# A change to a kernel

A Trainium2 kernel in raw Bass. Each change is traced through the code before it is run; then its result is given, and at the end why.

## The inputs

From the reference program:

~~~python
D_MODEL = 1024
BATCH = 1
SEQ = 256
DEPTH = 2
GRID_W = 64
CTX_LEN = 256
F32 = jnp.float32
EPS = 1e-6
HY_WIDTH = 256
POOL_WINDOWS = (2, 4, 8, 16)
POOL_WIDTH = 256
POOL_GROUP = POOL_WIDTH // len(POOL_WINDOWS)
MLA_HEADS = 8
QK_NOPE = 64
QK_ROPE = 32
V_DIM = 64
Q_LORA = 384
KV_LORA = 256
MLA_WIDTH = MLA_HEADS * V_DIM
D_MIX = HY_WIDTH + POOL_WIDTH + MLA_WIDTH
IN_WIDTH = 3 * HY_WIDTH + POOL_WIDTH + Q_LORA + KV_LORA + QK_ROPE
IN_SPLITS = (3 * HY_WIDTH,
             3 * HY_WIDTH + POOL_WIDTH,
             3 * HY_WIDTH + POOL_WIDTH + Q_LORA,
             3 * HY_WIDTH + POOL_WIDTH + Q_LORA + KV_LORA)
SM_SCALE = (QK_NOPE + QK_ROPE) ** -0.5
ROPE_THETA = 10000.0
Q_BLOCK = 128
SHORT_CONV = 3
FILT_EMB = 33
FILT_BANDS = (FILT_EMB - 1) // 2
FILT_HIDDEN = 64
DECAY_TARGET = 1e-2
FAST_DECAY_PCT = 0.3
SLOW_DECAY_PCT = 1.5
D_FF = 2816
N_EXPERTS = 8
TOP_K = 2
EXPERT_FF = 2816
N_DENSE = (DEPTH + 1) // 2
N_MOE = DEPTH // 2
~~~

The reference program's inputs, by name, type and shape:

~~~text
x: float32 [1, 256, 1024]
c: float32 [1, 1024]
ctx: float32 [1, 256, 1024]
c_ctx: float32 [1024]
norm1_g: float32 [2, 1024]
norm2_g: float32 [2, 1024]
w_ada: float32 [2, 1024, 6144]
b_ada: float32 [2, 6144]
w_in: float32 [2, 1024, 1696]
hy_short_w: float32 [2, 3, 768]
hy_short_b: float32 [2, 768]
filt_w1: float32 [2, 33, 64]
filt_b1: float32 [2, 64]
filt_freq1: float32 [2, 64]
filt_w2: float32 [2, 64, 64]
filt_b2: float32 [2, 64]
filt_freq2: float32 [2, 64]
filt_w3: float32 [2, 64, 512]
hy_bias: float32 [2, 256]
pool_w: float32 [2, 4, 64, 64]
pool_scale: float32 [2, 256]
q_norm_g: float32 [2, 384]
w_uq: float32 [2, 384, 768]
kv_norm_g: float32 [2, 256]
w_ukv: float32 [2, 256, 1024]
w_out: float32 [2, 1024, 1024]
ffn_wg: float32 [1, 1024, 2816]
ffn_wu: float32 [1, 1024, 2816]
ffn_wd: float32 [1, 2816, 1024]
moe_router: float32 [1, 1024, 8]
moe_wg: float32 [1, 8, 1024, 2816]
moe_wu: float32 [1, 8, 1024, 2816]
moe_wd: float32 [1, 8, 2816, 1024]
final_g: float32 [1024]
~~~

## The kernel

This version passes the check below. Parts that the changes do not touch are left out, as marked.

~~~python
import math
from contextlib import ExitStack
import concourse.bass as bass
import numpy as np
from concourse import mybir
F32 = mybir.dt.float32
F32R = mybir.dt.float32r
U32 = mybir.dt.uint32
I32 = mybir.dt.int32
ALU = mybir.AluOpType
ACT = mybir.ActivationFunctionType
AX = mybir.AxisListType
P = 128
D = 1024
L = 256
DEPTH = 2
KD = D // P
# ... lines 18 to 28 left out
HB = INB // 2
EPS = 1e-6
FF = 2816
NE = 8
FC = FF // 256
FH = 64
FE = 33
GRAN = 2048
RING = 3
FIRST_RING = 5
# ... lines 39 to 44 stand in the diff
TWO_PI_A = 6.28125
TWO_PI_B = 2 * math.pi - TWO_PI_A
ROUND = 1.5 * 2 ** 23
LAST = (NE, NE + 2, NE + 4, NE + 6)
KEPT = NE - 1
EMPTY = KEPT * CAP
PAR = {}
# ... lines 52 to 57 left out
def ffn_order():
    order = []
    for s in range(FC):
        order += [("gu", s, 0), ("gu", s, 1)]
        if s:
            order.append(("d", s - 1, 0))
    return order + [("d", FC - 1, 0)]
# ... lines 65 to 107 left out
def build(nc, io, table):
    with ExitStack() as ctx:
        def sb(name, shape, dt=F32):
            return ctx.enter_context(nc.sbuf_tensor(name, shape, dt))
        XT = sb("XT", [P, KD, 512])
# ... lines 113 to 134 left out
        expert_i = sb("expert_i", [1, COLS], I32)
# ... lines 136 to 145 left out
        PS = ctx.enter_context(nc.psum_tensor("PS", [P, 8, 512], F32))
        def sem(name):
            return ctx.enter_context(nc.semaphore(name))
        pe_done, act_done, dve_done = sem("pe_done"), sem("act_done"), sem("dve_done")
        raw_full = [sem(f"raw_full{i}") for i in range(FIRST_RING)]
        loaded = {"wide condition": (sem("wide_condition_loaded"), 16), "condition": (sem("condition_loaded"), 32), "start": (sem("start_loaded"), 64), "x": (sem("x_loaded"), 64), "route": (sem("route_tables_loaded"), 64),
                "stored": (sem("stored"), 32)}
        for l in range(DEPTH):
            loaded[f"hy {l}"] = (sem(f"hyena_tables_loaded{l}"), 32)
            loaded[f"pool {l}"] = (sem(f"pool_tables_loaded{l}"), 32)
            loaded[f"kv {l}"] = (sem(f"key_value_weights_loaded{l}"), 16)
# ... lines 157 to 163 stand in the diff
        x_yg, x_z = sem("x_y_gated"), sem("x_spread")
        x_first_low = sem("x_first_half_low")
        x_base, x_late, x_mean = sem("x_residual_added"), sem("x_late_added"), sem("x_first_half_mean")
        x_kept, x_weighted, x_empty = sem("x_rows_kept"), sem("x_rows_weighted"), sem("x_empty_row_zero")
# ... lines 168 to 174 stand in the diff
        def reader_of(job):
            return act_done if table["count"].get("read " + job, ("act", 1))[0] == "act" else dve_done
        def bank_of(job):
            return PS[:, table["bank"][job], :]
        def A(off, *shape):
            n = int(np.prod(shape))
            assert off + n <= NA
            v = arena[:, off:off + n]
            if len(shape) == 1:
                return v
            letters = "abcd"[:len(shape)]
            kw = {c: s for c, s in zip(letters[1:], shape[1:])}
            return v.rearrange(f"p ({' '.join(letters)}) -> p {' '.join(letters)}", **kw)
# ... lines 188 to 191 left out
        Xtok = A(0, 2, D)
# ... lines 193 to 221 left out
        crow = A(9216, 2, D)
        product = [A(0, D), A(8192, D)]
# ... lines 224 to 227 left out
        qT = A(15616, HEADS, 512)
        ropeq = A(19712, 512)
        ropek = A(20224, 2, 64)
        KT = A(0, HEADS, 512)
        V = A(4096, NT, 512)
# ... lines 233 to 242 stand in the diff
        gbf = A(7168, D)
        fdiag = A(8192, 8, P)
        rt = A(11264, 64)
        xg = A(9216, KD, 256)
        htmp = A(9216, 2, D)
        kept = A(8192, 2, D)
        back = [acc, kept]
        nothing = A(19776, 512)
        gated = A(5120, D)
# ... lines 252 to 258 left out
        def shift_row(half):
            return XT[:, 2 * half:2 * half + 2, 0:256]
        def shift_wide(k):
            return XT[:, 4 + k // 2, P * (k % 2):P * (k % 2) + P]
# ... lines 263 to 266 left out
        before = A(16512, P)
# ... lines 268 to 271 left out
        def x_raw(n):
            n = n % XRING
            if n < RING:
                return raw[:, n, :]
            return more_raw[n - RING] if n < 2 * RING else wide[:, n - 2 * RING, :]
# ... lines 277 to 279 left out
        for g, (kind, e, i) in enumerate(plan):
            n = counts.get((kind, e, i), 0)
            counts[(kind, e, i)] = n + 1
            gindex[(kind, e, i, n)] = g
        NG = len(plan)
        place, use, before_it, users = [], [], [], [[] for _ in range(FIRST_RING)]
        for g in range(NG):
            p = g % FIRST_RING if g < 2 * FIRST_RING else (g - 2 * FIRST_RING) % RING
            place.append(p)
            use.append(len(users[p]) + 1)
            before_it.append(users[p][-1] if users[p] else None)
            users[p].append(g)
        whole, slot, slot_before, in_slot, splits = [], [], [], [None] * RING, 0
        for g, (kind, l, i) in enumerate(plan):
            whole.append(kind in ("ada", "dot"))
            s = None if whole[g] else splits % RING
            slot.append(s)
            slot_before.append(None if whole[g] else in_slot[s])
            if not whole[g]:
                in_slot[s] = g
                splits += 1
# ... lines 301 to 306 stand in the diff
            return PS[:, 3 if m else (3, 2, 4, 5)[q], :].rearrange("p (k c) -> p k c", c=256)
        def kept_rows(i):
            return kept[:, i % 2, 0:CAP * 8]
        def y_part(t):
            return PS[:, 4 + t // 2, 256 * (t % 2):256 * (t % 2) + 256]
        def spread_bank(i, tt, n):
            return PS[:, (0 if tt and i in LAST else 6) + n, :]
        def ahead(g, n):
            return split_order[min(split_order.index(g) + n, len(split_order) - 1)]
        def raw_at(g):
# ... lines 317 to 329 stand in the diff
            if kind == "dot":
                return io["dot"][4 * e + i - (0 if e else 20)]
            return io[kind][e, i]
        blk = ctx.enter_context(nc.Block())
        layer_streams = {0: (0, 1), 1: (1,)}
        def attention_plan(streams):
            heads = [(s, h) for s in streams for h in range(HEADS)]
            units = [(n, j) for n, (s, h) in enumerate(heads) for j in range(1 + s)]
# ... lines 338 to 349 left out
        def _(eng):
            did = Steps(table, "pe")
            state = {"next": 0, "last": [None] * 8}
            def bank(job, b=None):
# ... lines 354 to 356 left out
                if state["last"][b]:
                    eng.wait_ge(reader_of(state["last"][b]), after("read " + state["last"][b]))
# ... lines 359 to 362 left out
            def granule(g):
                eng.wait_ge(dve_done, after(f"lo {g}"))
# ... lines 365 to 386 left out
            def turn(l, n):
# ... lines 388 to 447 left out
            def keep_busy(n, b):
                if state["last"][b]:
                    eng.wait_ge(reader_of(state["last"][b]), after("read " + state["last"][b]))
# ... lines 451 to 466 left out
            def project_in(l, streams):
                sp = span(streams)
                g = gindex[("ina", l, 0, 0)]
                hi, lo = granule(g)
# ... lines 471 to 481 left out
                for ct in range(2, 6):
                    g = gindex[("ina", l, ct // 2, 0)]
                    hi, lo = granule(g)
# ... lines 485 to 492 left out
                for b in range(2):
# ... lines 494 to 497 left out
                    for half in range(2):
                        g = gindex[("inb", l, 2 * b + half, 0)]
                        hi, lo = granule(g)
                        for t in ts:
                            if l and t < 2:
                                eng.wait_ge(dve_done, after(f"hT 1 1 {4 * half + 3} 0"))
                            for k in range(4):
                                kk, s = 4 * half + k, slice(HB * k, HB * k + HB)
# ... lines 506 to 648 left out
            def attention(l, streams):
                heads, units, first = attention_plan(streams)
# ... lines 651 to 663 left out
                def turn_p(u):
# ... lines 665 to 668 left out
                    for b in range(4):
                        at = P * b if s else 256 * (b // 2) + P * (b % 2)
# ... lines 671 to 674 left out
                def pv(pair):
                    s, h = heads[2 * pair]
                    eng.wait_ge(act_done, after(f"Vs {l}"))
                    for n in (2 * pair, 2 * pair + 1):
                        eng.wait_ge(act_done, after(f"pTs {l} {first[n] + s}"))
# ... lines 680 to 705 left out
            def gates():
                for half in range(2):
                    eng.wait_ge(act_done, after("diag"))
                    o = bank(f"gate {half}", 6 + half)
                    for j in range(4):
                        i = mm(o[:, P * j:P * j + P], ones[:, :], fdiag[:, 4 * half + j, :], start=True, stop=True)
                    i.then_inc(pe_done, 1)
                    did(f"gate {half}")
            def project_out(l, streams):
                sp = span(streams)
                for j in range(KD):
                    g = gindex[("out", l, j // 2, 0)]
                    hi, lo = granule(g)
# ... lines 719 to 732 left out
            def feed_forward():
                def gate_up(b, f):
                    fs = (0, 1) if f == 0 else (f,)
                    gs = [gindex[("ffn", 0, b + j, 0)] for j in range(len(fs))]
                    ws = [granule(g) for g in gs]
                    os = [[bank(f"gu {x} {n}", 2 * (x % 2) + n) for n in range(2)] for x in fs]
                    for k in range(KD):
                        if f == 0:
                            eng.wait_ge(dve_done, after(f"hT 0 2 {k} 1"))
                        for j, x in enumerate(fs):
                            hi, lo = ws[j]
                            for n in range(2):
                                s = slice(256 * k + P * n, 256 * k + P * n + P)
                                i = split3(os[j][n], hi[:, s], lo[:, s], hT_hi[:, k, :], hT_lo[:, k, :], k == 0, k == 7)
                            if k == KD - 1:
                                i.then_inc(pe_done, 1)
                                did(f"gu {x}", f"used {gs[j]}")
                def down(b, s):
                    g = gindex[("ffn", 0, b, 0)]
                    hi, lo = granule(g)
                    for f in range(2):
                        eng.wait_ge(dve_done, after(f"hlo {2 * s + f}"))
                    for j in range(KD):
                        o = bank(f"down {s} {j}", 4 + j % 3)
                        for f in range(2):
                            q = (2 * s + f) % 4
                            cs = slice(1024 * f + P * j, 1024 * f + P * j + P)
                            i = split3(o, hi[:, cs], lo[:, cs], h_hi[:, q, :], h_lo[:, q, :], f == 0, f == 1)
                        i.then_inc(pe_done, 1)
                        did(f"down {s} {j}", f"used {g}")
# ... lines 763 to 816 left out
            def gather(m, q):
                if q == 0:
                    eng.wait_ge(x_pick, m + 1)
                    if m >= NE // 2:
                        eng.wait_ge(x_pickTs, m - NE // 2 + 1)
                if m == 0 and q == 0:
                    eng.wait_ge(x_first_low, 2)
                if m == 0 and q == 2:
                    for tt in range(2):
                        eng.wait_ge(dve_done, after(f"xlo {tt} 1"))
                if m:
                    eng.wait_ge(x_tokens, 4 * m + q)
                o = gather_bank(m, q)
                for kk in range(2):
                    k = 2 * q + kk
                    for tt in range(2):
                        mm(o[:, kk, :], hT_hi[:, k, P * tt:P * tt + P], pick[:, tt, :], start=tt == 0, stop=False)
                        last = mm(o[:, kk, :], hT_lo[:, k, P * tt:P * tt + P], pick[:, tt, :], start=False, stop=tt == 1)
                last.then_inc(x_gather, 1)
            def turn_pick(m):
                eng.wait_ge(x_tokens, 4 * m + 4)
                eng.wait_ge(x_weights, m - NE // 2 + 2)
                if m >= NE // 2:
                    eng.wait_ge(x_late, 4 * (2 * m - NE) + 4)
                for par in range(2):
                    for tt in range(2):
                        last = mm(PS[0:CAP, 3, 256 * par + P * tt:256 * par + P * tt + P],
                                  pick[:, tt, P * par:P * par + CAP].bitcast(F32), weights_of_tokens[:, 2 * par + tt, :],
                                  start=True, stop=True)
                last.then_inc(x_pickT, 1)
            def spread(i, tts):
                eng.wait_ge(x_pickTs, (i - 1) // 2 - NE // 2 + 2)
                if i > NE:
                    eng.wait_ge(x_late, 4 * (i - NE) + 2 * tts[0])
                of = (i - 1) % 2
                for n in range(2):
                    eng.wait_ge(x_yg, 2 * (i - NE) + n + 1)
# ... lines 854 to 915 stand in the diff
                for q in range(4):
                    gather(i // 2, q)
                expert_passes(i, 2)
                last_spread(i + 2)
# ... lines 920 to 970 left out
        def _(eng):
# ... lines 972 to 974 left out
            def upto(g):
                while split["next"] <= min(g, NG - 1):
# ... lines 977 to 981 left out
                    if slot_before[n] is not None:
                        eng.wait_ge(pe_done, after(f"used {slot_before[n]}"))
# ... lines 984 to 986 left out
            def condition():
                eng.wait_ge(*loaded["condition"])
                act(csil[:, :, :], cvec[:, :, :], ACT.Silu).then_inc(act_done, 1)
# ... lines 990 to 1041 left out
            def square(l, w, streams, k):
                if w == 2:
                    eng.wait_ge(dve_done, after(f"res1 {l} {k}"))
                elif l == 1:
                    eng.wait_ge(dve_done, after(f"res2 {FC - 1} {k}"))
# ... lines 1047 to 1049 left out
                act(sq[:, k % 2, sp], XT[:, k, sp], ACT.Square).then_inc(act_done, 1)
                did(f"sq {l} {w} {k}")
            def deviation(l, w, streams):
# ... lines 1053 to 1055 left out
                act(small[:, 8 + a:8 + b], bank_of(f"ss {l} {w}")[:, a:b], ACT.Sqrt, bias=epsb[:, 0:1],
                    scale=1.0 / D).then_inc(act_done, 1)
# ... lines 1058 to 1189 left out
            def attention(l, streams):
                heads, units, first = attention_plan(streams)
# ... lines 1192 to 1245 left out
            def gates():
                for half in range(2):
                    eng.wait_ge(pe_done, after(f"gate {half}"))
                    nc.scalar.copy(gbf[:, 512 * half:512 * half + 512], bank_of(f"gate {half}")).then_inc(act_done, 1)
                    did("gb", f"read gate {half}")
# ... lines 1251 to 1253 left out
            def project_out(l, streams):
# ... lines 1255 to 1257 left out
                for k in range(KD):
# ... lines 1259 to 1265 left out
                    if l:
                        act(xg[:, k, :], XT[:, k, 256:512], ACT.Copy, scale=gsc[:, 1, 1, k, 1:2]).then_inc(act_done, 1)
# ... lines 1268 to 1280 left out
            def feed_forward():
                for b, (kind, s, half) in enumerate(order):
                    if b == 0:
                        upto(gindex[("ffn", 0, 1, 0)])
                        eng.wait_ge(*loaded["wide condition"])
                        act(crow, crow, ACT.Silu).then_inc(act_done, 1)
# ... lines 1287 to 1290 left out
                    if kind == "gu":
                        f = 2 * s + half
                        eng.wait_ge(pe_done, after(f"gu {f}"))
                        if f >= 2:
                            eng.wait_ge(dve_done, after(f"h {f - 2}"))
                        act(sgf[:, f % 2, :], bank_of(f"gu {f} 0"), ACT.Silu).then_inc(act_done, 1)
                        did(f"sg {f}", f"read gu {f} 0")
                        eng.wait_ge(dve_done, after(f"h {f}"))
                        if f >= 4:
                            eng.wait_ge(pe_done, after(f"down {f // 2 - 2} {KD - 1}"))
                        nc.scalar.copy(h_hi[:, f % 4, :], hf[:, f % 2, :]).then_inc(act_done, 1)
                        did(f"hhi {f}")
                    elif s == FC - 1:
                        root_table()
                        for k in range(KD):
                            square(1, 1, (0, 1), k)
            def gathered(m, q):
                eng.wait_ge(x_gather, 4 * m + q + 1)
                nc.scalar.copy(tokens_of(m)[:, 2 * q:2 * q + 2, :], gather_bank(m, q)).then_inc(x_tokens, 1)
            def save_pick(m):
# ... lines 1311 to 1317 stand in the diff
                nc.scalar.copy(kept_rows(i)[:, 512:768], PS[:, 5, 0:256]).then_inc(x_kept, 1)
            def weigh_first(tt):
                eng.wait_ge(rows_back, 64)
# ... lines 1321 to 1343 stand in the diff
                act(small[:, 249:250], epsb[:, 0:1], ACT.Sqrt)
                for tt in range(2):
                    for n in range(2):
                        eng.wait_ge(x_late, 4 * (i - NE) + 2 * tt + n + 1)
                        if f or tt:
# ... lines 1349 to 1353 left out
                    act(small[:, 50 + tt:51 + tt], small[:, 35 + 2 * tt:36 + 2 * tt], ACT.Sqrt, bias=small[:, 52 + tt:53 + tt],
                        scale=1.0 / D).then_inc(x_root, 1)
            def further(i):
                for q in range(4):
                    gathered(i // 2, q)
# ... lines 1359 to 1361 left out
            for l in range(DEPTH):
# ... lines 1363 to 1384 left out
                else:
# ... lines 1386 to 1396 left out
                    act(small[:, 249:250], epsb[:, 0:1], ACT.Silu).then_inc(act_done, 1)
# ... lines 1398 to 1409 left out
        def _(eng):
# ... lines 1411 to 1561 left out
            def project_in(l, streams):
# ... lines 1563 to 1569 left out
                for ct in range(6):
                    upto(ahead(gindex[("ina", l, 0, 0)], ct // 2 + 1 if ct < 5 else 4))
                    if l == 0 and ct == 0:
                        eng.wait_ge(dve_done, after(f"lo {gindex[('ina', 0, 1, 0)]}"))
# ... lines 1574 to 1717 left out
            def attention(l, streams):
                heads, units, first = attention_plan(streams)
# ... lines 1720 to 1761 left out
            def add_gated(o, l, j, k, streams, name):
                for s in streams:
                    q = slice(256 * s, 256 * s + 256)
                    v.scalar_tensor_tensor(out=XT[:, k, q], in0=o[:, q], scalar=mod[:, l, j + k, s:s + 1],
                                           in1=XT[:, k, q], op0=ALU.mult, op1=ALU.add).then_inc(dve_done, 1)
# ... lines 1767 to 1802 left out
            def feed_forward():
                for b, (kind, s, half) in enumerate(order):
                    g = gindex[("ffn", 0, b, 0)]
                    upto(ahead(g, 2 if kind == "gu" else 1))
                    if kind == "gu":
                        f = 2 * s + half
                        eng.wait_ge(act_done, after(f"sg {f}"))
                        if f >= 2:
                            eng.wait_ge(act_done, after(f"hhi {f - 2}"))
                        v.tensor_tensor(hf[:, f % 2, :], bank_of(f"gu {f} 1"), sgf[:, f % 2, :], ALU.mult).then_inc(dve_done, 1)
# ... lines 1813 to 1817 left out
                    else:
                        if s == 0:
                            eng.wait_ge(dve_done, after("dots 0 23"))
                        for k in range(KD):
                            eng.wait_ge(pe_done, after(f"down {s} {k}"))
# ... lines 1823 to 1880 left out
            def token_low(tt, half):
                eng.wait_ge(act_done, after(f"xhi {tt} {half}"))
                own = slice(4 * half, 4 * half + 4), slice(P * tt, P * tt + P)
                v.tensor_tensor(hT_lo[:, own[0], own[1]],
                                htmp[:, tt, 512 * half:512 * half + 512].rearrange("p (k c) -> p k c", c=P),
                                hT_hi[:, own[0], own[1]].bitcast(F32), ALU.subtract).then_inc(dve_done, 1)
# ... lines 1887 to 1901 left out
            def plan_passes(n):
# ... lines 1903 to 1920 left out
                if n == 2:
                    v.tensor_copy(expert_f[:, 0:NE], iota8[:, :]).then_inc(dve_done, 1)
                    did("experts of slots")
                    eng.wait_ge(dve_done, after("weights of experts"))
# ... lines 1925 to 1934 left out
                if 5 <= n < 5 + COLS - NE:
                    x = n - 5
                    if x == 0:
                        eng.wait_ge(dve_done, after(f"cum {2 * NE - 1}"))
                        eng.wait_ge(dve_done, after("experts of slots"))
# ... lines 1940 to 1955 left out
                if n == 5 + COLS - NE:
# ... lines 1957 to 1963 left out
                    v.tensor_copy(expert_i[:, :], expert_f[0:1, :]).then_inc(dve_done, 1)
# ... lines 1965 to 1995 left out
            def choose_tokens(m):
                if m >= NE // 2:
                    eng.wait_ge(x_pickT, m - NE // 2 + 1)
                elif m:
                    eng.wait_ge(x_gather, 4 * m)
                for par in range(2):
                    for tt in range(2):
                        where = place_s[:, tt, 2 * m + par:2 * m + par + 1]
                        last = v.tensor_scalar(pick[:, tt, P * par:P * par + P], iota, where, None, ALU.is_equal)
                last.then_inc(x_pick, 1)
            def weigh_tokens(m):
# ... lines 2007 to 2009 left out
                for par in range(2):
                    for tt in range(2):
                        c = 2 * m + par
                        last = v.tensor_scalar(weights_of_tokens[:, 2 * par + tt, :], ident[:, :], comb_s[:, tt, c:c + 1], None,
# ... lines 2014 to 2020 stand in the diff
                else:
                    eng.wait_ge(x_base, 6)
                for n in range(2):
                    for q in (2 * n, 2 * n + 1):
                        a, c = slice(32 * q, 32 * q + 32), slice(256 * q, 256 * q + 256)
                        for t in range(BLK):
                            last = v.tensor_tensor(gated[32 * t:32 * t + 32, c], y_part(t)[a, :], gbf[a, c], ALU.mult)
                    last.then_inc(x_yg, 1)
# ... lines 2029 to 2042 left out
            def add_late(i, tt):
                for n in range(2):
                    q = slice(512 * n, 512 * n + 512)
                    eng.wait_ge(x_z, 4 * (i - NE) + (2 * n + tt if i in LAST else 2 * tt + n) + 1)
                    if i > NE:
                        eng.wait_ge(x_late, 4 * (i - NE))
# ... lines 2049 to 2082 stand in the diff
                f = (i - NE) // 2
                for tt in range(2):
                    add_late(i, tt)
                for tt in range(2):
                    eng.wait_ge(x_sq, 4 * f + 2 * tt + 1)
                    v.tensor_scalar(small[:, 52 + tt:53 + tt], small[:, 34 + 2 * tt:35 + 2 * tt], 1.0 / D, EPS, ALU.mult,
# ... lines 2089 to 2098 left out
            for l in range(DEPTH):
# ... lines 2100 to 2115 left out
                else:
# ... lines 2117 to 2128 left out
                    more = eng.value_load(second[0:1, 0:1], min_val=0, max_val=SLOTS - NE)
# ... lines 2130 to 2136 left out
        def _(eng):
            for j in range(4):
                eng.dma_start(XT[:, 2 * j:2 * j + 2, :], io["x"][:, 2 * j:2 * j + 2, :]).then_inc(loaded["x"][0], 16)
            for g, (kind, e, i) in enumerate(plan):
                w = width(kind)
                b = before_it[g]
                if b is not None and plan[b][0] == "ada":
                    eng.wait_ge(pe_done, after(f"used {b}"))
                elif b is not None and plan[b][0] == "dot":
                    eng.wait_ge(dve_done, after(f"used {b}"))
# ... lines 2147 to 2174 stand in the diff
                    further(NE + 2)
                    with eng.If(more > 4):
                        further(NE + 4)
                        eng.wait_ge(x_out, 8)
                    eng.wait_ge(x_out, 6)
# ... lines 2180 to 2186 left out
        def _(eng):
            def load(name, *pairs):
                s = loaded[name][0]
                for dst, src in pairs:
                    eng.dma_start(dst, src).then_inc(s, 16)
# ... lines 2192 to 2196 left out
            for l in range(DEPTH):
# ... lines 2198 to 2200 left out
                if l == 0:
                    eng.wait_ge(pe_done, after(f"used {gindex[('ada', 0, 2 * BEFORE - 2, 0)]}"))
# ... lines 2203 to 2217 left out
            def token_low(tt):
                eng.wait_ge(act_done, after(f"xhi {tt} 0"))
                own = slice(P * tt, P * tt + P)
                nc.gpsimd.tensor_tensor(hT_lo[:, 0:4, own], htmp[:, tt, 0:512].rearrange("p (k c) -> p k c", c=P),
                                        hT_hi[:, 0:4, own].bitcast(F32), ALU.subtract).then_inc(x_first_low, 1)
            def row_of(n, tt):
                eng.indirect_dma_start(back[n][:, tt, :], None, io["rows"][:, :],
                                       bass.IndirectOffsetOnAxis(ap=idx8[:, 0, 2 * tt + n:2 * tt + n + 1],
                                                                 axis=0)).then_inc(rows_back, 16)
# ... lines 2227 to 2232 left out
            for i in range(1, NE):
                eng.wait_ge(x_kept, 2 * i)
# ... lines 2235 to 2240 left out
            for n in range(2):
                eng.wait_ge(rows_stored[n], 64 * ((KEPT + n) // 2))
# ... lines 2243 to 2246 left out
def lay(inputs):
    f = lambda n: np.asarray(inputs[n])
    c = np.ascontiguousarray
    io = {}
    io["x"] = c(np.concatenate([f("ctx")[0], f("x")[0]], axis=0).T.reshape(KD, P, 512).transpose(1, 0, 2))
    io["cvec"] = c(np.stack([f("c_ctx"), f("c")[0]], axis=-1).reshape(KD, P, 2).transpose(1, 0, 2))
    io["crow"] = c(np.broadcast_to(np.stack([f("c_ctx"), f("c")[0]]), (P, 2, D)))
    io["ada"] = c(f("w_ada")[:1, :, :5120].reshape(1, 2, 4, P, 10, 512).transpose(0, 4, 1, 3, 2, 5).reshape(1, 20, P, GRAN))
    dot = f("w_ada").transpose(0, 2, 1).reshape(DEPTH * 24, 2, P, D).transpose(0, 2, 1, 3).reshape(DEPTH * 24, P, GRAN)
    io["dot"] = c(dot[20:])
    w_in = f("w_in")
    io["ina"] = c(w_in[:, :, :3 * HY].reshape(DEPTH, KD, P, 3, 256).transpose(0, 3, 2, 1, 4).reshape(DEPTH, 3, P, GRAN))
    a = w_in.shape[2] - ROPE
# ... lines 2260 to 2278 stand in the diff
    for i, (kind, s, half) in enumerate(ffn_order()):
        if kind == "gu":
            both = np.stack([g5[:, :, 2 * s + half], u5[:, :, 2 * s + half]], axis=2)
            ffn[0, i] = both.transpose(1, 0, 2, 3).reshape(P, GRAN)
# ... lines 2283 to 2289 stand in the diff
        lo, hi = PAR[name]
        par[:a.shape[-1], :, lo:hi] = a.reshape(DEPTH, hi - lo, a.shape[-1]).transpose(2, 0, 1)
    for name, src in (("g1", "norm1_g"), ("g2", "norm2_g"), ("bada", "b_ada"), ("qg", "q_norm_g"), ("kvg", "kv_norm_g"),
                      ("sw", "hy_short_w"), ("sb", "hy_short_b"), ("hyb", "hy_bias"), ("psc", "pool_scale")):
        put(name, f(src).reshape(DEPTH, -1, P))
    for name, src in (("b1", "filt_b1"), ("f1", "filt_freq1"), ("b2", "filt_b2"), ("f2", "filt_freq2")):
        put(name, f(src).reshape(DEPTH, 1, FH))
    io["par"] = par
    uq = f("w_uq").reshape(DEPTH, KQ, P, HEADS, NOPE + ROPE)
    uq = np.concatenate([uq, uq[..., NOPE + ROPE // 2:], uq[..., NOPE:NOPE + ROPE // 2]], axis=-1)
    io["wuq"] = c(uq.transpose(0, 2, 1, 3, 4).reshape(DEPTH, P, KQ * HEADS * P))
    ukv = f("w_ukv").reshape(DEPTH, KKV, P, HEADS, 2, NOPE)
    io["wukv"] = c(ukv.transpose(0, 2, 1, 4, 3, 5).reshape(DEPTH, P, KKV * 1024))
# ... lines 2303 to 2321 left out
    tt = (t / (L - 1)).astype(np.float32)
# ... lines 2323 to 2335 left out
    for g, win in enumerate(WINDOWS):
        for i in range(L):
            lo, hi = max(i - win // 2, 0), min(i + win // 2, L)
# ... lines 2339 to 2363 left out
        io = {k: nc.dram_tensor(f"in_{k}", v.shape, F32, kind="ExternalInput").ap() for k, v in data.items()}
# ... lines 2365 to 2370 left out
~~~

## The check

Each version is built for the chip and then run in the instruction-level simulator with its race detector on. The run must end, and the outputs must be finite and agree with the reference within bounds. A version can fail by a data race, a semaphore race, a deadlock, NaN or inf, wrong values, a read of memory that it has not written, or a refusal by the build. The simulator fills memory that was never written with NaN and refuses most reads of bytes that still belong to an earlier tile.

## Change 1, to the kernel above

~~~diff
--- before.py
+++ after.py
@@ -39,6 +39,7 @@
 BEFORE = 4
 CAP = 96
 BLK = CAP // 32
+PARTS = (1024, 1024, 768)
 XRING = 11
 SLOTS = NE + 6
 COLS = SLOTS
@@ -157,7 +158,7 @@
             loaded[f"q {l}"] = (sem(f"query_weights_loaded{l}"), 32)
         loaded["rope keys"] = (sem("rope_keys_loaded"), 16)
         x_used = sem("x_used")
-        x_silu, x_h, x_turned = sem("x_silu"), sem("x_h"), sem("x_turned")
+        x_bank, x_silu, x_h, x_turned = sem("x_bank"), sem("x_silu"), sem("x_h"), sem("x_turned")
         x_pick, x_gather = sem("x_pick"), sem("x_gather")
         x_tokens = sem("x_tokens_saved")
         x_weights, x_pickT, x_pickTs = sem("x_weights_of_tokens"), sem("x_pickT"), sem("x_pickT_saved")
@@ -168,7 +169,6 @@
         rows_stored = [sem(f"rows_stored{n}") for n in range(2)]
         empty_stored, rows_back = sem("empty_row_stored"), sem("rows_back")
         x_sq, x_root, x_inv, x_out = sem("x_squared"), sem("x_rooted"), sem("x_inverted"), sem("x_out")
-        NGR = 3 * FC
         x_full = [sem(f"x_full{i}") for i in range(XRING)]
         def after(name):
             return table["count"].get(name, (None, 1))[1]
@@ -233,10 +233,9 @@
         qtmp = A(6144, 512)
         prob = A(7936, 4, 512)
         probT = A(9984, 4, 4, 256)
-        f_turned = A(2048, 2, BLK, 64)
         weights_of_tokens = A(3584, 4, P)
-        sg = A(4096, 2, BLK, 64)
-        hh = A(4480, BLK, 64)
+        sg = A(4096, 2, 256)
+        hh = A(4608, 2, 256)
         pickT = A(10240, 2, 256)
         squares = A(4096, D)
         acc = A(5120, 2, D)
@@ -301,6 +300,7 @@
         split_order = [g for g in range(NG) if not whole[g]]
         tokens_even = wide[:, 2 * RING - 1, :].rearrange("p (k c) -> p k c", c=256)
         tokens_odd = XT[:, 0:4, :].rearrange("p a (b c) -> p (a b) c", c=256)
+        f_turned = XT[:, 4:8, :].rearrange("p a c -> p (a c)")[:, 0:1536].rearrange("p (n t c) -> p n t c", n=2, c=256)
         def tokens_of(m):
             return tokens_odd if m % 2 else tokens_even
         def gather_bank(m, q):
@@ -317,13 +317,15 @@
             return raw[:, place[g], :] if place[g] < RING else first_raw[place[g] - RING]
         order = ffn_order()
         fpos = {x: i for i, x in enumerate(order)}
-        used_after = {}
+        stream = []
         for first, n in ((0, NE), (NE, 2), (NE + 2, 2), (NE + 4, 2)):
-            for st in range(FC * first, FC * (first + n) + 1):
-                turns = [("gu", st, 0), ("gu", st, 1)] if st < FC * (first + n) else []
-                turns += [("d", st - 1, 0)] if st > FC * first else []
-                for kind, at, half in turns:
-                    used_after[at // FC, fpos[kind, at % FC, half]] = len(used_after) + 1
+            steps = [(i, b) for i in range(first, first + n) for b in range(len(PARTS))]
+            for now, last in zip(steps + [None], [None] + steps):
+                if now:
+                    stream += [now + ("gu", k) for k in range(KD)]
+                if last:
+                    stream += [last + ("d", k) for k in range(PARTS[last[1]] // 256)]
+        used_after = {x: n + 1 for n, x in enumerate(stream)}
         def width(kind):
             return 4 * HB if kind == "inb" else GRAN
         def source(kind, e, i):
@@ -854,62 +856,72 @@
                     for tt in tts:
                         mm(spread_bank(i, tt, n), pickT[0:CAP, of, P * tt:P * tt + P],
                            gated[0:CAP, 512 * n:512 * n + 512], start=True, stop=True).then_inc(x_z, 1)
-            def expert_granule(i, j):
-                eng.wait_ge(x_full[j % XRING], 16 * (NGR // XRING * i + j // XRING + 1))
-                return x_raw(j)
-            def gate_up(i, s):
+            def expert_granule(*x):
+                n = used_after[x] - 1
+                eng.wait_ge(x_full[n % XRING], 16 * (n // XRING + 1))
+                return x_raw(n)
+            def gate_up(i, b):
                 x = tokens_of(i // 2)
-                if FC * i + s >= 2:
-                    eng.wait_ge(x_h, FC * i + s - 1)
-                if s == 0 and i in LAST:
+                n = PARTS[b] // 2
+                if b == 0 and i in LAST:
                     eng.wait_ge(x_late, 4 * (i - NE) + 4)
                     eng.wait_ge(x_sq, 2 * (i - NE) + 4)
-                if s == 0:
+                if b == 0:
                     eng.wait_ge(x_tokens, 4 * (i // 2) + 4)
-                for half in range(2):
-                    w = expert_granule(i, fpos["gu", s, half])
+                for k in range(KD):
+                    w = expert_granule(i, b, "gu", k)
                     for t in range(BLK):
+                        part = BLK * (len(PARTS) * i + b) + t
+                        if k == 0 and part >= BLK:
+                            eng.wait_ge(x_h, part - BLK + 1)
                         own = slice(P * (i % 2) + 32 * t, P * (i % 2) + 32 * t + 32)
-                        for k in range(4):
-                            for c in range(4):
-                                at = 512 * k + P * c
-                                last = mm(PS[32 * c:32 * c + 32, (FC * i + s) % 2, P * t:P * t + P], x[:, 4 * half + k, own],
-                                          w[:, at:at + P], start=half == 0 and t == 0 and k == 0,
-                                          stop=half == 1 and k == 3, skip_group_check=True)
+                        for c in range(4):
+                            last = mm(PS[32 * c:32 * c + 32, t, 0:n], x[:, k, own], w[:, n * c:n * c + n], start=k == 0,
+                                      stop=k == KD - 1)
+                        if k == KD - 1 and t < BLK - 1:
+                            last.then_inc(x_bank, 1)
                     last.then_inc(x_used, 1)
-            def down(i, s):
-                w = expert_granule(i, fpos["d", s, 0])
-                f = f_turned[:, (FC * i + s) % 2, :, :]
-                eng.wait_ge(x_turned, FC * i + s + 1)
-                if s == 0 and 0 < i < NE:
+            def down(i, b):
+                part = len(PARTS) * i + b
+                f = f_turned[:, part % 2, :, :]
+                for t in range(BLK):
+                    eng.wait_ge(x_turned, BLK * part + t + 1)
+                if b == 0 and 0 < i < NE:
                     eng.wait_ge(x_kept, 2 * i)
-                elif s == 0 and i:
+                elif b == 0 and i:
                     eng.wait_ge(x_yg, 2 * (i - NE) + 2)
-                for b in range(2):
-                    for t in range(BLK):
-                        for q in range(4):
-                            at = 1024 * b + 256 * q
-                            last = mm(y_part(t)[32 * q:32 * q + 32, :], f[:, t, 32 * b:32 * b + 32], w[:, at:at + 256],
-                                      start=s == 0 and b == 0 and t % 2 == 0, stop=s == FC - 1 and b == 1,
-                                      skip_group_check=True)
-                last.then_inc(x_used, 1)
+                for k in range(PARTS[b] // 256):
+                    w = expert_granule(i, b, "d", k)
+                    for kk in range(2):
+                        first = b == 0 and k == 0 and kk == 0
+                        for t in range(BLK):
+                            for q in range(4):
+                                at = 1024 * kk + 256 * q
+                                last = mm(y_part(t)[32 * q:32 * q + 32, :], f[:, t, 64 * k + 32 * kk:64 * k + 32 * kk + 32],
+                                          w[:, at:at + 256], start=first and t % 2 == 0,
+                                          stop=b == len(PARTS) - 1 and k == PARTS[b] // 256 - 1 and kk == 1,
+                                          skip_group_check=True)
+                    last.then_inc(x_used, 1)
             def expert_passes(first, n):
+                def beside(i, turn):
+                    if i > NE and i not in LAST and turn in (2, 4):
+                        spread(i, (turn // 4,))
+                    if i % 2 and i + 1 < NE and 1 <= turn <= 4:
+                        gather(i // 2 + 1, turn - 1)
+                    if i % 2 == 0 and turn == 3 and i + 2 >= NE:
+                        turn_pick(i // 2)
+                    if i == 0 and turn == 2:
+                        gates()
                 for i in range(first, first + n):
-                    for s in range(FC):
-                        gate_up(i, s)
-                        if s:
-                            down(i, s - 1)
+                    for b in range(len(PARTS)):
+                        gate_up(i, b)
+                        beside(i, 2 * b)
+                        if b:
+                            down(i, b - 1)
                         elif i > first:
-                            down(i - 1, FC - 1)
-                        if i > NE and i not in LAST and s in (2, 4):
-                            spread(i, (s // 4,))
-                        if i % 2 and i + 1 < NE and s in (3, 5, 7, 9):
-                            gather(i // 2 + 1, (s - 3) // 2)
-                        if i % 2 == 0 and s == 6 and i + 2 >= NE:
-                            turn_pick(i // 2)
-                        if i == 0 and s == 2:
-                            gates()
-                down(first + n - 1, FC - 1)
+                            down(i - 1, len(PARTS) - 1)
+                        beside(i, 2 * b + 1)
+                down(first + n - 1, len(PARTS) - 1)
             def last_spread(i):
                 spread(i, (0, 1))
             def further(i):
@@ -1311,7 +1323,7 @@
                 eng.wait_ge(x_pickT, m - NE // 2 + 2)
                 nc.scalar.copy(pickT[0:CAP], PS[0:CAP, 3, :].rearrange("p (a b) -> p a b", b=256)).then_inc(x_pickTs, 1)
             def keep_rows(i):
-                eng.wait_ge(x_used, used_after[i - 1, NGR - 1])
+                eng.wait_ge(x_used, used_after[i - 1, 2, "d", 2])
                 if i > 2:
                     eng.wait_ge(rows_stored[i % 2], 64 * ((i - 1) // 2))
                 nc.scalar.copy(kept_rows(i)[:, 0:512], PS[:, 4, :]).then_inc(x_kept, 1)
@@ -1321,23 +1333,30 @@
                 act(acc[:, tt, :], acc[:, tt, :], ACT.Copy, scale=small[:, 46 + tt:47 + tt]).then_inc(x_weighted, 1)
             def expert_passes(first, n):
                 for i in range(first, first + n):
-                    for s in range(FC):
-                        step = FC * i + s
-                        eng.wait_ge(x_used, used_after[i, fpos["gu", s, 1]])
-                        gate = PS[:, step % 2, 0:P * BLK].rearrange("p (t u f) -> p t u f", u=2, f=64)[:, :, 1, :]
-                        act(sg[:, step % 2, :, :], gate, ACT.Silu).then_inc(x_silu, 1)
-                        if s == 0 and first < i < NE:
+                    for b in range(len(PARTS)):
+                        w = PARTS[b] // 4
+                        for t in range(BLK):
+                            part = BLK * (len(PARTS) * i + b) + t
+                            if t < BLK - 1:
+                                eng.wait_ge(x_bank, (BLK - 1) * (len(PARTS) * i + b) + t + 1)
+                            else:
+                                eng.wait_ge(x_used, used_after[i, b, "gu", KD - 1])
+                            if part > 1:
+                                eng.wait_ge(x_h, part - 1)
+                            act(sg[:, part % 2, 0:w], PS[:, t, w:2 * w], ACT.Silu).then_inc(x_silu, 1)
+                        if b == 0 and first < i < NE:
                             keep_rows(i)
-                        if i % 2 and i + 1 < NE and s in (3, 5, 7, 9):
-                            gathered(i // 2 + 1, (s - 3) // 2)
-                        if i % 2 == 0 and s == 6 and i + 2 >= NE:
+                        if i % 2 and i + 1 < NE:
+                            for q in ((0,), (1, 2), (3,))[b]:
+                                gathered(i // 2 + 1, q)
+                        if i % 2 == 0 and b == 1 and i + 2 >= NE:
                             save_pick(i // 2)
-                        if i == KEPT and s == 5:
+                        if i == KEPT and b == 1:
                             weigh_first(0)
                             weigh_first(1)
-                        if i == 0 and s == 0:
+                        if i == 0 and b == 0:
                             diagonal()
-                        if i == 0 and s == 3:
+                        if i == 0 and b == 1:
                             gates()
             def last_norm(i):
                 f = (i - NE) // 2
@@ -2014,7 +2033,7 @@
                                                ALU.mult)
                 last.then_inc(x_weights, 1)
             def gate_y(i):
-                eng.wait_ge(x_used, used_after[i - 1, NGR - 1])
+                eng.wait_ge(x_used, used_after[i - 1, 2, "d", 2])
                 if i > NE:
                     eng.wait_ge(x_z, 4 * (i - NE))
                     eng.wait_ge(x_out, (i - NE) // 2 * 2 + 2 if i % 2 else i - NE)
@@ -2049,34 +2068,33 @@
                     v.tensor_tensor(Xtok[:, tt, q], spread_bank(i, tt, n), Xtok[:, tt, q], ALU.add).then_inc(x_late, 1)
             def expert_passes(first, n):
                 for i in range(first, first + n):
-                    for s in range(FC):
-                        step = FC * i + s
-                        eng.wait_ge(x_silu, step + 1)
-                        if step:
-                            eng.wait_ge(x_turned, step)
-                        up = PS[:, step % 2, 0:P * BLK].rearrange("p (t u f) -> p t u f", u=2, f=64)[:, :, 0, :]
-                        v.tensor_tensor(hh, up, sg[:, step % 2, :, :], ALU.mult).then_inc(x_h, 1)
-                        eng.wait_ge(x_h, step + 1)
-                        if step > 1:
-                            eng.wait_ge(x_used, used_after[(step - 2) // FC, fpos["d", (step - 2) % FC, 0]])
-                        v.transpose(f_turned[:, step % 2, :, :].rearrange("p t c -> p (t c)"),
-                                    hh.rearrange("p t c -> p (t c)")).then_inc(x_turned, 1)
-                        if s == 0 and i > NE and i not in LAST:
+                    for b in range(len(PARTS)):
+                        w = PARTS[b] // 4
+                        for t in range(BLK):
+                            part = BLK * (len(PARTS) * i + b) + t
+                            eng.wait_ge(x_silu, part + 1)
+                            if part > 1:
+                                eng.wait_ge(x_turned, part - 1)
+                            v.tensor_tensor(hh[:, part % 2, 0:w], PS[:, t, 0:w], sg[:, part % 2, 0:w], ALU.mult).then_inc(x_h, 1)
+                            eng.wait_ge(x_h, part + 1)
+                            v.transpose(f_turned[:, part // BLK % 2, t, 0:w], hh[:, part % 2, 0:w]).then_inc(x_turned, 1)
+                        if b == 0 and i > NE and i not in LAST:
                             gate_y(i)
-                        if s % 2 and i in (0, 2, 4):
-                            plan_passes(5 * (i // 2) + s // 2)
-                        if i > NE and i not in LAST and s in (2, 4):
-                            add_late(i, s // 4)
-                        if i % 2 and i + 1 < NE and s == 1:
+                        if i in (0, 2, 4):
+                            for x in ((0, 1), (2, 3), (4,))[b]:
+                                plan_passes(5 * (i // 2) + x)
+                        if i > NE and i not in LAST and b:
+                            add_late(i, b - 1)
+                        if i % 2 and i + 1 < NE and b == 0:
                             choose_tokens(i // 2 + 1)
-                        if i % 2 == 0 and s == 5 and i + 2 >= NE:
+                        if i % 2 == 0 and b == 0 and i + 2 >= NE:
                             weigh_tokens(i // 2)
-                        for tt in range(2):
-                            if i == KEPT and s == 6:
+                        if i == KEPT and b == 1:
+                            for tt in range(2):
                                 add_rows(tt)
-                            if i == KEPT and s == 7:
+                            for tt in range(2):
                                 add_gate(tt)
-                            if i == KEPT and s == 8:
+                            for tt in range(2):
                                 add_residual(tt)
             def last_norm(i):
                 gate_y(i)
@@ -2147,28 +2165,29 @@
                 elif b is not None:
                     eng.wait_ge(dve_done, after(f"lo {b}"))
                 eng.dma_start(raw_at(g)[:, 0:w], source(kind, e, i)).then_inc(raw_full[place[g]], 16)
-            def expert_stream(i, expert):
-                for j in range(NGR):
-                    if i or j >= XRING:
-                        at = NGR * i + j - XRING
-                        eng.wait_ge(x_used, used_after[at // NGR, at % NGR])
-                    elif j < RING:
-                        eng.wait_ge(dve_done, after(f"lo {users[j][-1]}"))
-                    elif j < 2 * RING:
+            def expert_stream(first, n, experts):
+                for at, (i, b, kind, k) in enumerate(stream):
+                    if not first <= i < first + n:
+                        continue
+                    if at >= XRING:
+                        eng.wait_ge(x_used, at - XRING + 1)
+                    elif at < RING:
+                        eng.wait_ge(dve_done, after(f"lo {users[at][-1]}"))
+                    elif at < 2 * RING:
                         eng.wait_ge(dve_done, after("projected 1"))
                     else:
-                        eng.wait_ge(pe_done, after(f"used {in_slot[(j - 2 * RING) % RING]}"))
-                    src = io["moe"][i, j] if expert is None else io["moe"][bass.ds(expert, 1), j].rearrange(
+                        eng.wait_ge(pe_done, after(f"used {in_slot[(at - 2 * RING) % RING]}"))
+                    name, j = ("moe_d", 4 * b + k) if kind == "d" else ("moe_gu", KD * b + k) if b < 2 else ("moe_last", k)
+                    src = io[name][i, j] if experts is None else io[name][bass.ds(experts[i - first], 1), j].rearrange(
                         "a p n -> (a p) n")
-                    eng.dma_start(x_raw(j), src).then_inc(x_full[j % XRING], 16)
-            for i in range(NE):
-                expert_stream(i, None)
+                    w = 2 * PARTS[b] if kind == "gu" else GRAN
+                    eng.dma_start(x_raw(at)[:, 0:w], src).then_inc(x_full[at % XRING], 16)
+            expert_stream(0, NE, None)
             eng.wait_ge(dve_done, after("plan"))
             more = eng.value_load(second[0:1, 0:1], min_val=0, max_val=SLOTS - NE)
             def further(i):
-                for n in range(i, i + 2):
-                    expert = eng.value_load(expert_i[0:1, n:n + 1], min_val=0, max_val=NE - 1)
-                    expert_stream(n, expert)
+                experts = [eng.value_load(expert_i[0:1, n:n + 1], min_val=0, max_val=NE - 1) for n in range(i, i + 2)]
+                expert_stream(i, 2, experts)
             with eng.If(more > 0):
                 further(NE)
                 with eng.If(more > 2):
@@ -2260,19 +2279,10 @@
     inb = np.concatenate([w_in[:, :, 3 * HY:], w_in[:, :, a + ROPE // 2:], w_in[:, :, a:a + ROPE // 2]], axis=2)
     io["inb"] = c(inb.reshape(DEPTH, 2, 4, P, 2, HB).transpose(0, 4, 1, 3, 2, 5).reshape(DEPTH, 4, P, 4 * HB))
     io["out"] = c(f("w_out").reshape(DEPTH, KD, P, 4, 256).transpose(0, 3, 2, 1, 4).reshape(DEPTH, 4, P, GRAN))
-    def swiglu(wg, wu, wd):
-        n = wg.shape[0]
-        out = np.empty((n, 3 * FC, P, GRAN), wg.dtype)
-        gu = out.reshape(n, 3 * FC, P, 4, 4, 2, 64)
-        g7, u7 = (w.reshape(n, 2, 4, P, FC, 4, 64) for w in (wg, wu))
-        d6 = wd.reshape(n, FC, 4, 2, 32, D)
-        for i, (kind, s, half) in enumerate(ffn_order()):
-            if kind == "gu":
-                gu[:, i, :, :, :, 0, :] = u7[:, half, :, :, s].transpose(0, 2, 1, 3, 4)
-                gu[:, i, :, :, :, 1, :] = g7[:, half, :, :, s].transpose(0, 2, 1, 3, 4)
-            else:
-                out[:, i] = d6[:, s].transpose(0, 1, 3, 2, 4).reshape(n, P, GRAN)
-        return out
+    def gate_up(at, part):
+        wg, wu = f("moe_wg")[0][:, :, at:at + part], f("moe_wu")[0][:, :, at:at + part]
+        both = np.stack([w.reshape(NE, KD, P, 4, part // 4) for w in (wu, wg)], axis=4)
+        return both.reshape(NE, KD, P, 2 * part)
     ffn = np.empty((1, 3 * FC, P, GRAN), np.float32)
     g5, u5 = (f(w)[0].reshape(KD, P, 2 * FC, P) for w in ("ffn_wg", "ffn_wu"))
     d4 = f("ffn_wd")[0].reshape(FC, 2, P, D)
@@ -2283,7 +2293,14 @@
         else:
             ffn[0, i] = d4[s].transpose(1, 0, 2).reshape(P, GRAN)
     io["ffn"] = ffn
-    io["moe"] = swiglu(f("moe_wg")[0], f("moe_wu")[0], f("moe_wd")[0])
+    io["moe_gu"] = np.concatenate([gate_up(0, PARTS[0]), gate_up(PARTS[0], PARTS[1])], axis=1)
+    io["moe_last"] = c(gate_up(PARTS[0] + PARTS[1], PARTS[2]))
+    d, at = [], 0
+    for part in PARTS:
+        w = f("moe_wd")[0][:, at:at + part].reshape(NE, 4, part // 256, 2, 32, D).transpose(0, 2, 1, 4, 3, 5)
+        d.append(w.reshape(NE, part // 256, P, GRAN))
+        at += part
+    io["moe_d"] = np.concatenate(d, axis=1)
     io["router"] = c(f("moe_router")[0].reshape(KD, P, NE).transpose(1, 0, 2))
     par = np.zeros((P, DEPTH, NPAR), np.float32)
     def put(name, a):
~~~

### Trace

1. The hunks, in order.
- `PARTS = (1024, 1024, 768)`: three parts per expert, 2816 in all.
- New semaphore `x_bank`; `NGR` removed.
- `sg` becomes `A(4096, 2, 256)`, `hh` becomes `A(4608, 2, 256)`; the arena `f_turned` goes.
- `f_turned` now lies in `XT[:, 4:8, :]`, first 1536 floats, shape [2, 3, 256].
- `stream` and `used_after` are keyed `(i, b, kind, k)`.
- PE: `gate_up` writes bank `t` (0 to 2), columns `0:n`; `down` loops over k; `beside` places `spread`, `gather`, `turn_pick`, `gates`.
- ACT: `keep_rows` key; Silu per `t`; side calls moved to b.
- DVE: `gate_y` key; product and transpose per `t`; side calls moved; the `x_used` wait before the transpose is removed.
- SP: `expert_stream` follows `stream`, ring slot `at % XRING`.
- Host: `moe_gu`, `moe_last`, `moe_d`.

2. Ring. The stream runs gu(0,0) ×8, gu(0,1) ×8, d(0,0) ×4, gu(0,2) ×8, d(0,1) ×4, gu(1,0) ×8, d(0,2) ×3. PE issues in this order and increments `x_used` once per granule. One expert has 24 + 11 = 35 granules. Granule `at` = 11 waits for `x_used >= 1`, the use of granule 0 in the same slot; PE waits for `x_full[0] >= 32`. Granule 279 takes slot 4 and count 16·26. A slot's next DMA is issued only after PE passed the earlier wait, so no fill meets a wait early.

3. Shapes and layout. For b = 2: n = 384, w = 192, DMA width 1536 = 4·384, matching `moe_last`. `np.stack` puts `wu` then `wg` per c, so up is `0:w` and gate `w:2*w`, as DVE and ACT read them. After the 32×32 block transposes, partition 32c+j of column block m holds feature c·(part/4) + 32m + j. `down` uses m = 2k+kk; the host reshape `(NE, 4, part // 256, 2, 32, D)` gives row c·(part/4) + 64k + 32kk + j. The `moe_d` index `4 * b + k` ends at 10, of 11. Layouts agree.

4. PSUM flags and banks. Each (c, t) owns one bank × quadrant, with `start=k == 0`; n ≤ 512 fits a bank. In `down`, t = 0 starts bank 4, t = 1 overwrites on cleared bits in disjoint columns, t = 2 starts bank 5. PE rewrites bank t at part p after `x_h >= part - BLK + 1`, the DVE product of p−3, which followed `x_silu`. ACT waits for `x_bank` = 1, 2 for (0,0), 3, 4 for (0,1), and for t = 2 for `x_used` = 8 in (0,0), 16 in (0,1). Each matmul carries one increment. The Trainium skill, page "TensorE: Matmul & The Clock Gate", states that matmuls start and end in program order, so one increment covers the four c. Bank 2 is new: `gathered(0, 1)` reads it, covered by `x_tokens >= 4`. For `i in LAST`, banks 0 and 1 are covered by the `x_late` and `x_sq` waits.

5. `sg`, `hh`. They span 4096–4608 and 4608–5120, ending where `acc` and `gated` begin. `sg` reuse waits for `x_h >= part - 1`, `hh` reuse for `x_turned >= part - 1`. Both lie inside `squares = A(4096, D)`. At part 72 ACT's Silu follows PE's `x_sq >= 4` wait through `x_bank`, which orders it after the squares.

6. The removed wait: can the transpose overwrite a slot of `f_turned` that `down` still reads? Write B = 3i+b. Transposes of B write slot B%2; down(B−2) reads it. PE order is gu(B−1), down(B−2), gu(B). The transpose of B follows `x_h`, `x_silu` and `x_bank` or `x_used`, all raised by matmuls of gu(B), which end after down(B−2). For B = 2: down(0) uses granules 16–19, gu(2) granules 20–27. The chain replaces the wait. Columns read: 64·2+64 = 192 for b = 2, exactly those written.

7. The new home of `f_turned`. It covers `XT[:, 4:7, :]`, disjoint from `tokens_odd`. Earlier readers printed: `shift_wide`, ACT's `xg` copy, `square`, `add_gated`. The first transpose follows `x_silu` ← `x_bank` ← `x_tokens >= 4` ← `gather(0, q)` ← `xlo`, which stands after layer 1's norm. ACT's earlier reads finish before `xhi`, which `xlo` awaits. The users of `shift_wide` and the `add_residual` body are left out; the residual in the printed `add_late` sits in `Xtok`.

8. Deadlock, ordinary gathers (i = 1, 3, 5). PE: gu(i,0), down(i−1,2), gather q0, gu(i,1), q1, down(i,0), q2, gu(i,2), q3. q0 needs `x_pick`, raised by DVE after its (i,0) parts, which need only gu(i,0) and `x_gather >= 4m`. q1 needs `x_tokens >= 4m+1`, from `gathered` q0 in ACT's b = 0, after `keep_rows(i)`, whose down(i−1,2) precedes q0. down(i,0) needs `x_kept >= 2i`, also b = 0. q2 needs gathered q1, after the Silus of (i,1), already produced. No cycle forms. `tokens_of(m)` is overwritten after gu(i−2 or earlier) has finished.

9. `gates` at i = 0. PE turn 2 waits for "diag", from ACT's b = 0; ACT's `gates()` at b = 1 waits for PE turn 2, before down(0,0). Acyclic. Banks 6 and 7 are otherwise unused then.

10. `turn_pick(3)` at i = 6, turn 3. It needs `x_weights >= 1`, from `weigh_tokens` at DVE's (6,0). `save_pick(3)` sits at ACT's b = 1 and needs turn 3, preceded by down(6,0), which needs `x_kept >= 12` and the (6,0) transposes. All earlier. For i = 8: m = 4, `x_late >= 4` is raised in the first `last_norm`.

11. `spread` at i = 9. `gate_y(9)` at DVE b = 0 needs down(8,2), issued after gu(9,0). Turn 2 needs `x_yg` 3, 4, `x_late >= 4`, and `x_pickTs >= 2` from `save_pick(4)`. down(9,0) waits for `x_yg >= 4`. `add_late(9, 0)` at b = 1 waits for `x_z` 5, 6; turn 4 waits for `x_late >= 6` before reusing banks 6 and 7; `add_late(9, 1)` waits for 7, 8. gu(9,2) needs `x_h` of (9,1), raised before `add_late`. The chain advances.

12. i = 7, b = 1. ACT's `weigh_first` waits for `rows_back >= 64`, which rests on `rows_stored` and `x_kept >= 14`, raised at b = 0. PE reaches gu(7,2) meanwhile and waits only in down(7,2). `add_rows`, `add_gate`, `add_residual` keep their order, and both `tt` of each run together; their bodies and internal waits are left out.

13. `plan_passes`. Indices run 0–4, 5–9, 10–14 in order, but now two calls are adjacent: (0,1), (2,3), (5,6), (7,8), (10,11), (12,13). A product, two waits and a transpose used to stand between them. The Trainium skill, page "VectorE: DVE Perf Modes", warns that a same-engine read-after-write needs a semaphore or an intervening instruction. Printed waits exist at n = 2, and at n = 5 (`cum`, "experts of slots"); n = 11 is `5 + COLS - NE` and follows n = 10 directly. The lines deciding each pair are left out. Also left out is whether `choose_tokens(1)` at (1,0) needs more than n ≤ 4; it had n ≤ 4 before and has them now.

14. Weighing. The printed lines show no cycle, no unordered access and consistent layouts. The open risks, in order: a dependency between adjacent `plan_passes` calls, then a late reader of `XT[:, 4:7]`; both lie in omitted lines. The riskiest printed access is the transpose into `f_turned` without its `x_used` wait, closed by `eng.wait_ge(x_silu, part + 1)` through `x_bank`. The forecast is a pass.

Verdict before the run: it passes the check (chance of passing: 72 in 100).

### Result

The version passed the check. It also gave the right result on a Trainium2 chip.

## Why change 1 passed

A near version failed with a semaphore race:

~~~text
SemaphoreRace: PE (I-4503) increments semaphore 123:x_used from 7 to 8 and is not ordered after SP (I-18444)'s wait for it >= 1, which can be met by PE (I-4411) (incremented it to 1) and also by this update: on hardware the wait may pass after either.
~~~

From that version to this one:

~~~diff
--- before.py
+++ after.py
@@ -881,9 +881,5 @@
                         if k == KD - 1 and t < BLK - 1:
                             last.then_inc(x_bank, 1)
-                    if k == KD - 1:
-                        last.then_inc(x_bank, 1)
-                        eng.sem_inc(x_used, 1)
-                    else:
-                        last.then_inc(x_used, 1)
+                    last.then_inc(x_used, 1)
             def down(i, b):
                 part = len(PARTS) * i + b
@@ -1342,5 +1338,8 @@
                         for t in range(BLK):
                             part = BLK * (len(PARTS) * i + b) + t
-                            eng.wait_ge(x_bank, part + 1)
+                            if t < BLK - 1:
+                                eng.wait_ge(x_bank, (BLK - 1) * (len(PARTS) * i + b) + t + 1)
+                            else:
+                                eng.wait_ge(x_used, used_after[i, b, "gu", KD - 1])
                             if part > 1:
                                 eng.wait_ge(x_h, part - 1)
~~~

The change could most easily have broken at the last granule of `gate_up`, which must tell ScalarE that bank 2 is complete and tell SP that the ring slot is free. Here one signal does both: `last.then_inc(x_used, 1)` rides on the last matmul, and ScalarE waits for `used_after[i, b, "gu", KD - 1]`, 8 for the first part.

The near version gave that matmul `x_bank` and raised `x_used` with `eng.sem_inc(x_used, 1)`. The step from 7 to 8 is granule k = 7, so I-4503 is likely that line. The wait for 1 is likely SP's `x_used >= at - XRING + 1` at `at` = 11, which refills slot 0.

The deciding rule is in the Trainium skill, page "PSUM — Partial Sum Buffer": an increment made by a sequencer instruction can fire once earlier matmuls are dispatched, while one attached to the matmul fires on completion. The message agrees: the loose increment is ordered neither after SP's wait nor after the increment by I-4411 that the wait counts. A refill could then overwrite weights still being read (not run on a chip).

With every `x_used` increment on a matmul, and matmuls completing in program order (page "TensorE: Matmul & The Clock Gate"), count n means that granules 0 to n−1 have been read.

The trace in hindsight. Steps 2 and 4 decided it: one `x_used` increment per granule, on matmuls completing in order. Step 14 ranked another access as riskiest.

False:
- Step 4, "Each matmul carries one increment": 10 of the 96 in one `gate_up` call do (8 `x_used`, 2 `x_bank`).
- Step 6, "all raised by matmuls": VectorE raises `x_h`, ScalarE `x_silu`; the chain still holds.
- Step 13, "A product, two waits and a transpose": two products, eight waits and two transposes stood between calls.

Steps 7, 9, 10, 12 and 13 rested partly on left-out lines. The race detector flagged neither adjacent `plan_passes` calls nor a late reader of `XT[:, 4:7]`, and the chip's output was right for these inputs.

To carry over. When one matmul must release two waiters, check that every increment of a counting semaphore such as `x_used` is attached to a matmul rather than issued alone by the sequencer with nothing that orders it after the waits on lower counts or after the increments they count. The second waiter can wait on the same count.
